# A change to a kernel

A Trainium2 kernel in raw Bass. Each change is traced through the code before it is run; then its result is given, and at the end why.

## The inputs

From the reference program:

~~~python
D_MODEL = 1024
BATCH = 1
SEQ = 256
DEPTH = 2
HEAD_DIM = 64
N_SB_HEADS = 12
SB_WIDTH = N_SB_HEADS * HEAD_DIM
N_MEM_HEADS = 4
MEM_WIDTH = N_MEM_HEADS * HEAD_DIM
MEM_TOKENS = 256
MIX_WIDTH = SB_WIDTH + MEM_WIDTH
POOL_WINDOWS = (2, 4, 8, 16)
N_POOL_GROUPS = len(POOL_WINDOWS)
POOL_WIDTH = SB_WIDTH
POOL_GROUP = POOL_WIDTH // N_POOL_GROUPS
D_FF = -(-8 * D_MODEL // (3 * 256)) * 256
SB_BLOCK = 128
N_A_LAYERS = DEPTH // 2
N_B_LAYERS = DEPTH - N_A_LAYERS
EPS = 1e-6
DEPTH_2 = 1
N_HEADS_A = 8
N_IDX_HEADS = 8
IDX_DIM = 32
TOPK_TOKENS = 256
N_HEADS_B = 8
N_KV_GROUPS_B = 2
HEADS_PER_GROUP = N_HEADS_B // N_KV_GROUPS_B
CMP_BLOCK = 32
CMP_STRIDE = 16
CMP_HIDDEN = 128
SLC_BLOCK = 64
N_SLC_BLOCKS = 16
WINDOW = 512
FORCED_SCORE = 1.0e4
N_BUCKETS = 32
MAX_DISTANCE = 128
D_FF_2 = 4 * D_MODEL
Q_BLOCK_A = 128
Q_BLOCK_B = 64
W_QA = N_HEADS_A * HEAD_DIM
W_KA = HEAD_DIM
W_VA = HEAD_DIM
W_QI = N_IDX_HEADS * IDX_DIM
W_KI = IDX_DIM
W_WI = N_IDX_HEADS
def setup_inputs(seed=0):
    out = dict(first_inputs(seed))
    for name, value in second_inputs(seed + 1).items():
        if name != "x":
            out[name + "_2"] = value
    return out
def setup_inputs(seed=0):
    import zlib
    import numpy as np
    out = dict(_drawn_inputs(seed))
    spreads = {}
    factors = {'mem_norm': 8.0,
     'kv_norm': 2.841,
     'b_norm_mix': 4.897,
     'norm_mix_2': 3.283,
     'cmp_pe_k_2': 8.0,
     'cmp_pe_v_2': 3.078,
     'norm_mlp_2': 3.141,
     'norm_final_2': 2.727}
    for name, (base, spread) in spreads.items():
        noise = np.random.default_rng([zlib.crc32(name.encode()), seed]).standard_normal(out[name].shape)
        drawn = base * np.exp(spread * noise) if base else spread * noise
        out[name] = __import__('jax').numpy.asarray(drawn.astype(out[name].dtype))
    for name, factor in factors.items():
        out[name] = (out[name] * factor).astype(out[name].dtype)
    return out
~~~

## The kernel

This version passes the check below. Parts that the changes do not touch are left out, as marked.

~~~python
import math
from contextlib import ExitStack
import numpy as np
import concourse.bass as bass
from concourse import mybir
S = 256
D = 1024
P = 128
KC = D // P
FF1 = 2816
FF2 = 4096
SB = 768
# ... lines 13 to 23 left out
C_QA, C_KA, C_VA, C_QI, C_KI, C_WI, C_QB, C_KVB, C_GB = 0, 512, 576, 640, 896, 928, 936, 1448, 2216
# ... lines 25 to 32 left out
U0, G0, EMPTIED_BY, PAIR = {}, {}, [], []
# ... lines 34 to 49 left out
def emptied(g, engine):
    return EMPTIED_BY[:g + 1].count(engine)
# ... lines 52 to 61 left out
def build(nc, A):
    fp32, f32r, i32 = mybir.dt.float32, mybir.dt.float32r, mybir.dt.int32
    ACT, ALU, AX = mybir.ActivationFunctionType, mybir.AluOpType, mybir.AxisListType
    ctx = ExitStack()
    with ctx:
# ... lines 67 to 100 left out
        pc = place("pc", 512)
# ... lines 102 to 142 left out
        strip = over("strip", 16 * 384)
# ... lines 144 to 146 left out
        ps = ctx.enter_context(nc.psum_tensor("ps", [P, 8, 512], fp32))
# ... lines 148 to 152 left out
        s_gact, s_gdve = sem("groups_emptied_act"), sem("groups_emptied_dve")
# ... lines 154 to 166 left out
        s_qk, s_qkc = sem("qk_transposed"), sem("qk_copied")
        s_lg, s_m, s_e, s_p = sem("logits"), sem("row_max"), sem("exps"), sem("probs")
# ... lines 169 to 176 left out
        s_x2p, s_x2h, s_x2, s_gel, s_cmpp, s_cmpc = (sem(n) for n in ("cmp_tokens", "cmp_hi", "cmp_lo",
            "cmp_gelu", "cmp_kv", "cmp_kv_copied"))
        s_clr = sem("cmp_logits_read")
        s_uarg, s_tanh = sem("gelu_arg"), sem("gelu_tanh")
        s_clg, s_clm, s_cex, s_cp, s_cpt, s_cptc = (sem(n) for n in ("cmp_logits", "cmp_shifted", "cmp_exps",
# ... lines 182 to 207 left out
        def bank(b, lo=0, hi=512):
            return ps[:, b, lo:hi]
        def both(t, cols, lo, n=512):
# ... lines 211 to 234 left out
        cmx, csum, crec = (tiny[:, 32 + 16 * n:48 + 16 * n] for n in range(3))
# ... lines 236 to 254 left out
        pc_v = pc[:, :].rearrange("p (h n) -> p h n", h=16)[:, :, 0:15]
# ... lines 256 to 278 left out
        def _(sp):
# ... lines 280 to 290 left out
            def load(us, i, src, n=UNIT):
                if not (isinstance(i, int) and us + 4 * i < NRAW):
                    sp.wait_ge(s_mm, 4 * i + us - NRAW + 1)
                sp.dma_start(ring(raw, us)[:, 0:n], src).then_inc(s_raw[us % NRAW], 16)
# ... lines 295 to 341 left out
        def _(pool):
# ... lines 343 to 360 left out
            for n, (rows, part, at) in enumerate(GROUP_PARTS):
                dst, src = (t[rows, :].rearrange("p (z n) -> p z n", z=2)[:, :, lo:lo + 192]
# ... lines 363 to 365 left out
                nc.gpsimd.tensor_copy(dst, src).then_inc(s_gw, 1)
                pool.wait_ge(s_gw, 2 * n + 1)
                nc.gpsimd.tensor_tensor(g_lo[rows, :].rearrange("p (z n) -> p z n", z=2)[:, :, at:at + 192], src,
                                        dst.bitcast(fp32), ALU.subtract).then_inc(s_gw, 1)
# ... lines 370 to 384 left out
            pool.dma_start(strip[:, :].rearrange("p (h c) -> p h c", h=16),
                           bass.AP(A["table"].tensor, 0, [[1, P], [512, 16], [1, 384]])).then_inc(s_strip, 16)
# ... lines 387 to 396 left out
            pool.wait_ge(s_gact, emptied(G0["front"] + 1, "act"))
            copied(X_KC, C_KC + HD, -HD, HD)
            copied(X_VC, C_VC + HD, -HD, HD)
            pool.wait_ge(s_gact, emptied(G0["front"] + 2, "act"))
# ... lines 401 to 403 left out
            pool.wait_ge(s_gact, emptied(G0["front_rest"], "act"))
# ... lines 405 to 418 left out
        def _(act):
# ... lines 420 to 422 left out
            def link(ins):
                chain[0] += 1
                ins.then_inc(s_act, 1)
                act.wait_ge(s_act, chain[0])
# ... lines 427 to 440 left out
            def transposed_hi(k, dsts, banks):
                for r in banks:
                    act.wait_ge(s_tp, 4 * k + r + 1)
                    for j in range(2):
                        for g, hi in dsts:
                            c = 2 * r + j
                            src = bank(4 + r, S * j, S * j + S)
# ... lines 448 to 452 left out
            def enter_norm(norm, prev, set_, dsts, following, rows_first=False, squares_first=False):
# ... lines 454 to 459 left out
                act.wait_ge(s_gdve, emptied(G0[prev], "dve"))
# ... lines 461 to 464 left out
                act.wait_ge(s_gdve, emptied(G0[prev] + 1, "dve"))
# ... lines 466 to 492 left out
            def empty_group(g, view, norm, func=ACT.Copy, hi=512):
# ... lines 494 to 496 left out
                ins.then_inc(s_gact, 1)
# ... lines 498 to 539 left out
            def q_copy(k, dst, b, scale):
                act.wait_ge(s_qk, k)
                A_(dst, bank(b), ACT.Copy, scale=scale).then_inc(s_qkc, 1)
# ... lines 543 to 569 left out
            def corrections(job, counted, bs, b_of):
                if not isinstance(b_of, int) or b_of >= 2:
                    act.wait_ge(s_gdve, emptied(G0[job] - 1, "dve") + b_of - 1)
                A_(slices(slot(mlp_b, bs % 2)), quad_banks(bs % 2, S, 2 * S), ACT.Copy).then_inc(s_cor, 1)
            def gated_act(name, done, norm):
                def body(bs, i, entry=False):
# ... lines 576 to 587 left out
                    A_(h_hi[:, bass.ds(512 * bs + 1024 * i, 512)], slot(mlp_a, bs % 2, 512, 1024), ACT.Copy).then_inc(s_hhi, 1)
# ... lines 589 to 631 left out
            def sb_softplus(p):
                if p == 0:
                    for e in range(2):
                        act.wait_ge(s_abs, e + 1)
                        v = sb_half(sbE, 0, e)
                        link(A_(v, v, ACT.Exp))
# ... lines 638 to 640 left out
                for e in range(2):
# ... lines 642 to 644 left out
                    A_(v, v, ACT.Exp).then_inc(s_act, 1)
# ... lines 646 to 650 left out
            def sb_weights(p):
# ... lines 652 to 654 left out
                A_(sbW[:, 768 * (p % 2):768 * (p % 2) + 768].rearrange("p (z n) -> p z n", z=2),
                   ps[:, SB_BANK[p % 3]:SB_BANK[p % 3] + 2, 0:384], ACT.Exp).then_inc(s_wt, 1)
# ... lines 657 to 688 left out
            act.preload_act_table(ACT.Exp)
# ... lines 690 to 718 left out
            split_hi(U0["front_a"])
# ... lines 720 to 725 left out
            split_hi(U0["front_a"] + 1)
            act.wait_ge(s_gact, emptied(G0["front_rest"], "act"))
            A_(gb.rearrange("p (t n) -> p t n", t=2), both(front, W_FRONT, C_GB, 24), ACT.Exp, scale=-1.0)\
# ... lines 729 to 732 left out
            A_(gth, ga2, ACT.Exp, scale=-2.0).then_inc(s_tanh, 1)
# ... lines 734 to 736 left out
            q_copy(8, ch(TT, 4, 2), 6, HD ** -0.5)
            q_copy(9, ch(TT, 6, 2), 5, HD ** -0.5)
            act.wait_ge(s_cmpp, 1)
            A_(kcmpT, bank(7, 0, 30), ACT.Copy)
            A_(vcmp, bank(7, 128, 256), ACT.Copy).then_inc(s_cmpc, 1)
            split_hi(U0["gates"] + 1)
# ... lines 743 to 750 stand in the diff
                empty_group(G0["gates"] + b, both(gates, 2 * D, 512 * b), "front")
            n, a0 = len(CAUSAL_PAIRS), A0["nsa"]
            for p in range(n + 3):
                if p >= 4 and p % 2 == 0:
                    for end in ends_of(p - 4):
                        pair_hi(end, s_pv, a0 + 2 * p - 4)
                if 2 <= p < n + 2:
                    act.wait_ge(s_pv, a0 + 2 * p - 6)
                    for e in range(2):
                        act.wait_ge(s_pt, a0 + 2 * p - 3 + e)
# ... lines 761 to 763 left out
                if p < n:
                    for e in range(2):
                        a = a0 + 2 * p + e
                        act.wait_ge(s_m, a + 1)
                        for T, (lo, hi) in enumerate(CAUSAL):
                            v = prob_of(p, e, lo, hi)
                            ins = A_(v, v, ACT.Exp, bias=nmax[e][:, T:T + 1], scale=-1.0,
# ... lines 771 to 776 stand in the diff
                    act.wait_ge(s_cpt, 1)
                    A_(pct[:, :], bank(6), ACT.Copy).then_inc(s_cptc, 1)
                if p in GATE_EMPTY:
                    gate_block(GATE_EMPTY[p])
                if p in GATE_SPLIT:
                    split_hi(U0["gates"] + GATE_SPLIT[p])
            act.wait_ge(s_gact, emptied(G0["gates"] + 3, "act"))
# ... lines 784 to 793 left out
            def up2(bs, i, qs=(0, 1)):
# ... lines 795 to 800 left out
                A_(h_hi[:, bass.ds(1024 * bs + 2048 * i, 1024)], slot(mlp_a, bs % 2), ACT.Copy).then_inc(s_hhi, 1)
# ... lines 802 to 831 left out
        def _(dve):
            V = nc.vector
            chain = [0]
            def link(ins):
                chain[0] += 1
                ins.then_inc(s_dve, 1)
                dve.wait_ge(s_dve, chain[0])
            def split_lo(us, i=0, n=UNIT):
                dve.wait_ge(s_hi, us + 1 + 4 * i)
                V.tensor_tensor(ring(w_lo, us)[:, 0:n], ring(raw, us)[:, 0:n],
                                ring(w_hi, us)[:, 0:n].bitcast(fp32), ALU.subtract).then_inc(s_lo, 1)
# ... lines 843 to 848 left out
            def inverse_rms(name, tile=None):
# ... lines 850 to 852 left out
                link(V.scalar_tensor_tensor(v, ssq[:, 0:2][:, at], EPS, ssq[:, 2:4][:, at], ALU.add, ALU.add))
                link(V.tensor_scalar(y.bitcast(i32), v.bitcast(i32), -0.5, float(0x5F3759DF), ALU.mult, ALU.add))
                link(V.scalar_tensor_tensor(g, v, -0.5, y, ALU.mult, ALU.mult))
                for step in range(3):
                    link(V.tensor_tensor(e, g, y, ALU.mult))
                    ins = V.scalar_tensor_tensor(y, e, 1.5, y, ALU.add, ALU.mult)
                    if step < 2:
                        ins.then_inc(s_dve, 1)
                        chain[0] += 1
                        link(V.scalar_tensor_tensor(g, e, 1.5, g, ALU.add, ALU.mult))
                return ins
            def transposed_lo(k, dsts, banks):
                for r in banks:
                    dve.wait_ge(s_nhi, 4 * k + r + 1)
                    for j in range(2):
                        for g, hi, lo in dsts:
                            c = 2 * r + j
                            src, h = bank(4 + r, S * j, S * j + S), ch(hi, c).bitcast(fp32)
                            if g is None:
                                ins = V.tensor_tensor(ch(lo, c), src, h, ALU.subtract)
                            else:
                                ins = V.scalar_tensor_tensor(ch(lo, c), src, gam[:, g + c:g + c + 1], h,
                                                             ALU.mult, ALU.subtract)
# ... lines 876 to 881 left out
            def add_to_x(name, units, nb):
                half_done(name, nb, units)
                if name in ("a_down", "b_down"):
                    for T in range(2):
                        v = tok(x_sb, D, T)[:, 512 * nb:512 * nb + 512]
                        ins = V.scalar_tensor_tensor(v, bank(2 * PAIR[G0[name] + nb] + T), rst[name[0] + "_ffn"][:, T:T + 1], v,
                                                     ALU.mult, ALU.add)
# ... lines 889 to 891 left out
                V.tensor_tensor(v, v, pair_banks(PAIR[G0[name] + nb]), ALU.add).then_inc(s_gdve, 1)
# ... lines 893 to 912 left out
            def pair_lo(end, hi=m_hi, lo=m_lo, his=0):
                o, c = end
                dve.wait_ge(s_ohi, max(o + 1, his))
                V.tensor_tensor(ch(lo, c), out_of(o), ch(hi, c).bitcast(fp32),
                                ALU.subtract).then_inc(s_olo, 1)
# ... lines 918 to 921 left out
            def mem_max(stage, h):
                dve.wait_ge(s_lg, A0[stage] + h + 1)
                V.tensor_reduce(m_max[h], bank(MEM_L[h // 2] + h % 2).rearrange("p (t n) -> p t n", t=2),
                                AX.X, ALU.max, negate=True).then_inc(s_m, 1)
            def mem_norm(stage, h):
                dve.wait_ge(s_e, A0[stage] + h + 1)
                link(V.reciprocal(m_rec[h], m_sum[h]))
# ... lines 929 to 937 left out
            V.memset(pc[:, :], 0.0).then_inc(s_dve, 1)
            chain[0] += 1
            link(V.memset(cw[:, 60:80], 0.0))
            dve.wait_ge(s_idn, 2)
            V.tensor_tensor(stack, ident[0:60, 0:30], ident[0:60, 30:60], ALU.add).then_inc(s_stk, 1)
# ... lines 943 to 950 left out
            def part_lo(n, us=0):
                dve.wait_ge(*((s_hi, us + 1) if n == 3 else (s_inh, 3 * us + n) if us + n else (s_in0, 1)))
                v = slice(UNIT * us + FIRST_PARTS[n], UNIT * us + FIRST_PARTS[n] + 512)
                V.tensor_tensor(w_lo[:, v], raw[:, v], w_hi[:, v].bitcast(fp32), ALU.subtract)\
# ... lines 955 to 985 left out
            dve.wait_ge(s_gdve, emptied(G0["in"] + 1, "dve"))
# ... lines 987 to 1002 left out
            for half in range(2):
                for sums, rows, c0, g in ((SA, slice(0, P), 0, 0), (SA, slice(0, 64), 1, 0),
                                          (SB_, slice(64, P), 1, 1), (SB_, slice(0, P), 2, 1)):
                    c = c0 + 3 * half
                    V.scalar_tensor_tensor(U[rows, c, PAD:], sums[rows, c, PAD:], 1.0 / WINDOWS[g + 2 * half],
                                           U[rows, c, PAD:], ALU.mult, ALU.subtract).then_inc(s_pool, 1)
            def pooled_lo(n):
                dve.wait_ge(s_poolh, n + 1)
                v = slice(3 * S * n, 3 * S * n + 3 * S)
                V.tensor_tensor(pool_lo[:, v].rearrange("p (c n) -> p c n", n=S), U[:, 3 * n:3 * n + 3, PAD:],
                                pool_hi[:, v].rearrange("p (c n) -> p c n", n=S).bitcast(fp32), ALU.subtract)                    .then_inc(s_pooll, 1)
            pooled_lo(0)
            split_lo(U0["mem_b"] + 1)
            def grouped_lo(c):
                dve.wait_ge(s_ghi, c + 1)
                g = 8 * len(GAMMAS) + c
                V.scalar_tensor_tensor(ch(a_lo, c), bank(c % 2, 0, S), gam[:, g:g + 1], ch(a_hi, c).bitcast(fp32),
                                       ALU.mult, ALU.subtract).then_inc(s_glo, 1)
# ... lines 1021 to 1042 left out
            def gated_dve(name, done, norm):
                def body(bs, i, entry=False):
# ... lines 1045 to 1054 left out
                    V.tensor_tensor(slices(t), quad_banks(bs % 2, 0, S), slices(c_), ALU.add).then_inc(s_gdve, 1)
                    dve.wait_ge(s_gdve, emptied(G0[name] - 1, "dve") + b_of + 1)
# ... lines 1057 to 1064 left out
                    cols = bass.ds(512 * bs + 1024 * i, 512)
                    V.tensor_tensor(h_lo[:, cols], h, h_hi[:, cols].bitcast(fp32), ALU.subtract).then_inc(s_hlo, 1)
# ... lines 1067 to 1080 left out
            for c in range(KC):
# ... lines 1082 to 1084 left out
                ins = V.scalar_tensor_tensor(ch(m_lo, c), bank(4 + c // 2, S * (c % 2), S * (c % 2) + S), gam[:, g:g + 1],
                                             ch(m_hi, c).bitcast(fp32), ALU.mult, ALU.subtract)
# ... lines 1087 to 1093 left out
            def queries(nb):
                q = PAIR[G0["q"] + nb]
                V.scalar_tensor_tensor(slices(qTB[:, 1024 * nb:1024 * nb + 1024]), pair_banks(q).rearrange("p b (z n) -> p (b z) n", z=2),
                                       HD ** -0.5, rms_rows.unsqueeze(1).broadcast_to([P, 4, S]), ALU.mult, ALU.mult)\
                    .then_inc(s_gdve, 1)
            dve.wait_ge(s_half, HALF["q"] + 1)
            dve.wait_ge(s_rbq, 1)
            queries(0)
# ... lines 1102 to 1109 left out
            def sb_plus(p, heads=(0, 1)):
                for e in heads:
# ... lines 1112 to 1114 left out
                    V.scalar_tensor_tensor(sb_half(sbL, p, e), bank(SB_BANK[p % 3] + e, 0, 384), 0.0,
                                           sb_half(sbE, p, e), ALU.max, ALU.add).then_inc(s_sbl, 1)
# ... lines 1117 to 1124 left out
            queries(1)
# ... lines 1126 to 1164 left out
            link(inverse_rms("mix2"))
# ... lines 1166 to 1169 left out
            def x2_assemble(n):
                dve.wait_ge(s_x2t, n + 1)
                for par in range(2):
                    for g in range(2):
                        z = S * (g ^ par)
                        src = ps[64 * par:64 * par + 64, 5 + n, z + par:z + par + 1]
                        src = bass.AP(src.tensor, src.offset, [src.ap[0], [2, 16], [16, 15]])
                        pe_ = peT[64 * par:64 * par + 64, 16 * n:16 * n + 1]
                        pe_ = bass.AP(pe_.tensor, pe_.offset, [pe_.ap[0], [1, 16], [0, 15]])
                        dst = pb[64 * par:64 * par + 64, 480 * n:480 * n + 480]\
                            .rearrange("p (j g n) -> p j g n", j=16, g=2)[:, :, g, :]
                        ins = V.tensor_tensor(dst, src, pe_, ALU.add)
                ins.then_inc(s_x2p, 1)
            def x2_lo(n):
                dve.wait_ge(s_x2h, n + 1)
                V.tensor_tensor(x2(n, 1), x2_tokens(n), x2(n, 0).bitcast(fp32), ALU.subtract).then_inc(s_x2, 1)
# ... lines 1186 to 1192 left out
            dve.wait_ge(s_gact, emptied(G0["front"] + 2, "act"))
            V.tensor_scalar(wi.rearrange("p (t n) -> p t n", t=2), both(front, W_FRONT, C_WI, 8), (8 * 32) ** -0.5, None,
                            ALU.mult).then_inc(s_wi, 1)
            split_lo(U0["front_a"])
            def index_sum(h):
                dve.wait_ge(s_rl, h + 1)
                dve.wait_ge(*((s_ac, h) if h else (s_wi, 1)))
                for T, (lo, hi) in enumerate(CAUSAL):
# ... lines 1201 to 1205 left out
                    else:
                        ins = V.scalar_tensor_tensor(s_, r, w, s_, ALU.mult, ALU.add)
# ... lines 1208 to 1212 left out
            split_lo(U0["front_a"] + 1)
            dve.wait_ge(s_gbe, 1)
            link(V.tensor_scalar(gb, gb, -NEG, 1.0, ALU.min, ALU.add))
            V.reciprocal(gb, gb).then_inc(s_gb, 1)
            dve.wait_ge(s_hid, 1)
            link(V.tensor_copy(ga1, bank(7, 0, 60)))
            link(V.tensor_tensor(ga2, ga1, ga1, ALU.mult))
            link(V.tensor_scalar(ga2, ga2, 0.044715, 1.0, ALU.mult, ALU.add))
            link(V.tensor_tensor(ga2, ga2, ga1, ALU.mult))
# ... lines 1222 to 1225 left out
            link(V.tensor_scalar(gth, gth, 1.0, None, ALU.add))
            link(V.reciprocal(gth, gth))
# ... lines 1228 to 1230 left out
            n, a0 = len(CAUSAL_PAIRS), A0["nsa"]
# ... lines 1232 to 1241 left out
                    ins = V.match_replace(sc[:, lo:hi], top8[:, 8 * T:8 * T + 8], sc[:, lo:hi], TAKEN)
                return marked(ins)
            dve.wait_ge(s_strip, 32)
            dve.wait_ge(s_ac, 8)
            for T, (lo, hi) in enumerate(CAUSAL):
                ins = V.tensor_tensor(sc[:, lo:hi], sc[:, lo:hi], caus[:, 256 * T:256 * T + hi - lo], ALU.add)
# ... lines 1248 to 1272 stand in the diff
                link(V.tensor_scalar(csum, csum, 1.0e-30, None, ALU.max))
                link(V.reciprocal(crec, csum))
                dve.wait_ge(s_gb, 1)
                link(V.tensor_tensor(crec.rearrange("p (t n) -> p t n", t=2), crec.rearrange("p (t n) -> p t n", t=2),
                                     gb.rearrange("p (t n) -> p t n", t=2)[:, :, 0:8], ALU.mult))
                V.tensor_tensor(pc_v, pc_v, per_row(crec), ALU.mult).then_inc(s_cp, 1)
            for p in range(n + 3):
                if p >= 4 and p % 2 == 0:
                    ends = ends_of(p - 4)
                    for end in ends:
                        pair_lo(end, his=ends[-1][0] + 1)
                if p < n:
                    u = CAUSAL_PAIRS[p]
                    for e in range(2):
                        a = a0 + 2 * p + e
                        if p >= 2:
# ... lines 1289 to 1295 stand in the diff
                            ins = V.tensor_tensor_reduce(prob_of(p, e, lo, hi), logits_of(p, e, T), b_, -1.0, -NEG,
# ... lines 1297 to 1303 stand in the diff
                        replaced = top_taken(found)
                if p == 1:
                    split_lo(U0["gates"] + 2)
                if p in GATE_SPLIT_LO:
                    split_lo(U0["gates"] + GATE_SPLIT_LO[p])
                if p < n:
                    inverted = []
                    for e in range(2):
                        dve.wait_ge(s_e, a0 + 2 * p + e + 1)
                        inverted.append(marked(V.reciprocal(rrec[e], rsum[e])))
                    for e in range(2):
                        dve.wait_ge(s_dve, inverted[e])
                        for T, (lo, hi) in enumerate(CAUSAL):
                            v, r = prob_of(p, e, lo, hi), rrec[e][:, T:T + 1]
                            if u["gate"] is None:
                                ins = V.tensor_scalar(v, v, r, None, ALU.mult)
                            else:
# ... lines 1321 to 1326 stand in the diff
                    dve.wait_ge(s_dve, replaced)
                    V.tensor_scalar(sel[:, 0:384], sc[:, 0:384], TAKEN, NEG, ALU.not_equal, ALU.mult).then_inc(s_sel, 1)
            gv = gates[:, :].rearrange("p (t n) -> p t n", t=2)
            split_lo(U0["branch_a"])
            split_lo(U0["branch_a"] + 1)
            dve.wait_ge(s_mm, U0["branch_b"] + 2)
            dve.wait_ge(s_sig, 1)
# ... lines 1334 to 1338 left out
            for nb in range(2):
# ... lines 1340 to 1343 left out
                dve.wait_ge(s_gdve, emptied(G0["branch_a"] + nb, "dve"))
                V.tensor_tensor(va, va, vb, ALU.add).then_inc(s_mx, 1)
# ... lines 1346 to 1351 left out
            link(V.tensor_tensor(rms2, rst["mlp2"], rst["mlp2"], ALU.mult))
            def up2(bs, i, qs=(0, 1)):
# ... lines 1354 to 1360 left out
                V.tensor_tensor(slices(t), quad_banks(bs % 2, 0, S), slices(slot(mlp_b, bs % 2)), ALU.add).then_inc(s_gdve, 1)
                dve.wait_ge(s_gdve, emptied(G0["up2"] - 1, "dve") + b_of + 1)
                V.scalar_tensor_tensor(t, t, 0.0, t, ALU.max, ALU.mult).then_inc(s_gh, 1)
                dve.wait_ge(s_hhi, 22 + b_of + 1)
                cols = bass.ds(1024 * bs + 2048 * i, 1024)
                V.tensor_tensor(h_lo[:, cols], t, h_hi[:, cols].bitcast(fp32), ALU.subtract).then_inc(s_hlo, 1)
# ... lines 1367 to 1375 left out
            def last_add(T, n):
                dve.wait_ge(s_last, 2 * T + n + 1)
                lo, hi = LAST_COLUMNS[T][n]
                src = bank(4, 0, 256)
                if n < 2:
                    hi, src = lo + 512, bank(2 * PAIR[G0["down2"] + n] + T)
# ... lines 1382 to 1384 left out
                V.scalar_tensor_tensor(v, src, rms2[:, T:T + 1], v, ALU.mult, ALU.add).then_inc(s_xadd, 1)
# ... lines 1386 to 1390 left out
            def last_mean(T):
                n = len(LAST_COLUMNS[T]) - 1
                dve.wait_ge(s_ssq, NORM["final2"] + 2 * T + n)
                if T:
                    V.scalar_tensor_tensor(var[:, 1:2], last_sum(1, 0), EPS, last_sum(1, 1), ALU.add, ALU.add)\
                        .then_inc(s_mean, 1)
                else:
                    V.tensor_scalar(var[:, 0:1], last_sum(0, 0), EPS, None, ALU.add).then_inc(s_mean, 1)
            def last_rows(T):
# ... lines 1400 to 1403 left out
                link(V.tensor_scalar(e, last_sum(T, n), var[:, T:T + 1], -0.5, ALU.add, ALU.mult))
                dve.wait_ge(s_root, T + 1)
                link(V.reciprocal(g, g))
                link(V.scalar_tensor_tensor(e, e, g, g, ALU.mult, ALU.mult))
                V.scalar_tensor_tensor(y, e, 1.5, g, ALU.add, ALU.mult).then_inc(s_rst, 1)
# ... lines 1409 to 1422 left out
        def _(pe):
            MM = nc.tensor.matmul
# ... lines 1425 to 1427 left out
            def pair_free(g, q):
                before = [h for h in range(g) if q in PAIRS[h]]
                if before:
                    e = EMPTIED_BY[before[-1]]
                    pe.wait_ge(s_gact if e == "act" else s_gdve, emptied(before[-1], e))
            def mult_pieces(us, pieces, parts, first, last, before=None, need=None, inside=None):
                wp = [ring(t, us) for t in (w_hi, w_lo)]
                for n, (c, b, wd, off) in enumerate(pieces):
# ... lines 1436 to 1439 left out
                    for pn, (ap_, wp_) in enumerate(PASSES):
                        if inside and pn == 1:
                            inside()
                        for T in range(2):
                            ins = MM(ps[:, b + T, 0:wd], chT(parts[ap_], c, T), wp[wp_][:, off:off + wd],
# ... lines 1445 to 1450 left out
            def wide_job(name, n, parts, c0=0, before=None, need=None, tail=None, inside=None, between=None,
                         in_parts=False, by_tile=False):
                g = G0[name]
                lim = (c0, c0 + 2 * n - 1)
                def columns(j, nb, ks=(0, 1), inside=None):
                    return mult_pieces(U0[name] + j, [(c0 + 2 * j + k, 2 * PAIR[g + nb], 512, D * k + 512 * nb)
# ... lines 1457 to 1479 left out
                for j in range(first_j, last_j):
# ... lines 1481 to 1483 left out
                    pieces = [(c0 + 2 * j + k, 2 * PAIR[g + nb], 512, D * k + 512 * nb)
# ... lines 1485 to 1499 left out
                if by_tile:
                    for j in (n - 2, n - 1):
                        pe.wait_ge(s_lo, U0[name] + j + 1)
                    for T in range(2):
                        for i, (lo, hi) in enumerate(LAST_COLUMNS[T]):
                            for j in (n - 2, n - 1):
                                for k in range(2):
                                    c = c0 + 2 * j + k
                                    cols = slice(D * k + lo, D * k + hi)
                                    for pn, (ap_, wp_) in enumerate(PASSES):
                                        ins = MM(bank(4 if i == 2 else 2 * PAIR[g + i] + T, 0, hi - lo),
                                                 chT(parts[ap_], c, T),
                                                 ring((w_hi, w_lo)[wp_], U0[name] + j)[:, cols],
                                                 start=(i == 2 and c == c0 + 2 * n - 4 and pn == 0),
# ... lines 1514 to 1547 left out
            def x_flips(prev, nb):
                def call():
                    pe.wait_ge(s_gdve, emptied(G0[prev] + nb, "dve"))
# ... lines 1551 to 1651 left out
            def mem_logits(stage, p, qT, mkT):
                for T in range(2):
                    for e in range(2):
# ... lines 1655 to 1657 left out
                        if T:
                            ins.then_inc(s_lg, 1)
# ... lines 1660 to 1686 left out
            pe.wait_ge(s_gact, emptied(G0["mem_a"], "act"))
            two_chunks(5, mem_keys(0))
            memory_piece(1)
            pe.wait_ge(s_qkc, 1)
# ... lines 1691 to 1764 left out
            def blocks_loop(name, bs, i):
# ... lines 1766 to 1768 left out
                else:
                    pe.wait_ge(s_gdve, emptied(G0[name] - 1, "dve") + b_of - 1)
# ... lines 1771 to 1793 left out
            def b_round(r):
                pe.wait_ge(s_gact, emptied(G0["kv"] + 1, "act"))
                pe.wait_ge(s_qnl, r + 1)
                t, c0 = B_ROUNDS[r]
# ... lines 1798 to 1808 left out
            def query_rows():
                pe.wait_ge(s_qkc, 2)
# ... lines 1811 to 1815 left out
            def sb_scores(p):
# ... lines 1817 to 1832 left out
                for e in range(2):
                    r = slice(64 * e, 64 * e + 64)
                    MM(bank(banks[e], 256, 384), kTB[r, c + P:c + S], qTB[r, c + P:c + S], start=False, stop=False,
                       skip_group_check=True).then_inc(s_z, 1)
            def sb_sums(p):
                for e in range(2):
                    b = SB_BANK[p % 3] + e
                    pe.wait_ge(s_sbl, 2 * p + e + 1)
                    MM(bank(b, 0, 256), sb_tri, sb_half(sbL, p, e, 0, 256), start=False, stop=False,
                       skip_group_check=True)
                    MM(bank(b, 128, 256), sb_ones, sb_half(sbL, p, e, 256, 384), start=False, stop=False,
                       skip_group_check=True)
                    MM(bank(b, 256, 384), sb_tri, sb_half(sbL, p, e, 256, 384), start=False, stop=True,
                       skip_group_check=True).then_inc(s_tri, 1)
            def sb_values(p):
# ... lines 1848 to 1851 left out
                for e in range(2):
                    v0 = SB + HD * (2 * p + e)
                    MM(outs[e], tok(kvB, 2 * SB, 0)[:, v0:v0 + HD], sb_half(sbW, p, e, 0, 256), start=True, stop=False)
                for e in range(2):
                    v0 = SB + HD * (2 * p + e)
                    ins = MM(outs[e][:, P:S], tok(kvB, 2 * SB, 1)[:, v0:v0 + HD], sb_half(sbW, p, e, 256, 384),
# ... lines 1858 to 1885 left out
            pe.wait_ge(s_qkc, 5)
            pe.wait_ge(s_neg, 1)
            pe.wait_ge(s_idr, 1)
            pe.wait_ge(s_gdve, emptied(G0["q"], "dve"))
# ... lines 1890 to 1903 left out
            for p in range(5):
                sb_sums(p)
                if p == 1:
                    pe.wait_ge(s_gdve, emptied(G0["q"] + 1, "dve"))
# ... lines 1908 to 1940 left out
            def flip128(b, col, src, cols, src_col):
                for T in range(2):
                    ins = nc.tensor.transpose(bank(b, col + P * T, col + P * T + P),
                                              src[:, cols * T + src_col:cols * T + src_col + P], ident[:, :])
                return ins
            def cmp_flips():
                pe.wait_ge(s_gact, emptied(G0["front"] + 1, "act"))
# ... lines 1948 to 1955 left out
            def cmp_products(n):
# ... lines 1957 to 1961 left out
                for j in range(16):
                    at = 966 * n + 60 * j
                    ins = MM(ps[0:66, 7, 256 * n:256 * n + 256].rearrange("p (z n) -> p z n", z=2), m_hi[:, at:at + 66],
                             both_halves(us)[:, :, P * j:P * j + P], start=j == 0, stop=j == 15)
                ins.then_inc(s_mm, 1)
            def cmp_hidden():
                pe.wait_ge(s_stk, 1)
                pe.wait_ge(s_acc, 2)
                for n in range(2):
                    for z in range(2):
                        ins = MM(bank(7, 30 * n, 30 * n + 30), acc[:, 256 * n + P * z:256 * n + P * z + P], stack,
                                 start=z == 0, stop=z == 1)
                ins.then_inc(s_hid, 1)
            def index_products(four):
                if four:
                    pe.wait_ge(s_rl, 4)
                    pe.wait_ge(s_gact, emptied(G0["front_rest"], "act"))
                else:
                    pe.wait_ge(s_gact, emptied(G0["front"] + 2, "act"))
                for T, (lo, hi) in enumerate(CAUSAL):
                    for q in range(4):
                        r = slice(32 * q, 32 * q + 32)
                        c0 = S * (8 + four) + P * T
                        ins = MM(bank(INDEX_BANK[4 * four + q], lo, hi), TT[r, c0:c0 + P], TT[r, 11 * S:11 * S + hi - lo],
# ... lines 1986 to 1988 left out
            def queries(b, col):
                two_chunks(b, lambda c, T: tok(front, W_FRONT, T)[:, col + P * c:col + P * c + P])
# ... lines 1991 to 1994 left out
            def index_inputs():
                pe.wait_ge(s_gact, emptied(G0["front"] + 2, "act"))
                pe.wait_ge(s_pec, 1)
                queries(4, C_QI)
# ... lines 1999 to 2002 left out
            def cmp_kv():
                pe.wait_ge(s_gel, 1)
                for q in range(4):
                    MM(ps[32 * q:32 * q + 32, 7, 0:30], w2[:, 32 * (q % 2):32 * (q % 2) + 32], gel[:, 0:30],
                       start=True, stop=True)
                for g in range(2):
                    for q in range(4):
                        ins = MM(ps[32 * q:32 * q + 32, 7, P + HD * g:P + HD * g + HD], cw[:, 30 + 15 * g:62 + 15 * g],
                                 w2[:, HD:2 * HD], start=True, stop=True)
                ins.then_inc(s_cmpp, 1)
            def q_head(slot0, h, T):
                return TT[64 * (h % 2):64 * (h % 2) + 64, S * (slot0 + h // 2) + P * T:S * (slot0 + h // 2) + P * T + P]
            def cmp_logits():
                pe.wait_ge(s_cmpc, 1)
                pe.wait_ge(s_qkc, 9)
                for T in range(2):
# ... lines 2019 to 2025 stand in the diff
                pe.wait_ge(s_cp, 1)
                pe.wait_ge(s_qkc, 12)
                for hh in range(2):
                    for T in range(2):
                        ins = nc.tensor.transpose(bank(6, S * hh + P * T, S * hh + P * T + P),
                                                  pc[:, S * T + P * hh:S * T + P * hh + P], ident[:, :])
                ins.then_inc(s_cpt, 1)
            def front_a_piece(n):
                us, g = U0["front_a"] + n // 4, G0["front_a"]
# ... lines 2035 to 2041 left out
            def gate_piece(n):
                u, k = n // 4, n % 4
                us, g = U0["gates"] + u, G0["gates"] + u // 2
                if n % 8 == 0:
                    group_free(g)
                if k == 0:
                    pe.wait_ge(s_lo, us + 1)
                ins = mult_pieces(us, [(4 * (u % 2) + k, 2 * PAIR[g], 512, 512 * k)], AH, 0, KC - 1)
                if k == 3:
                    ins.then_inc(s_mm, 1)
# ... lines 2052 to 2061 left out
            pe.wait_ge(s_qkc, 7)
# ... lines 2063 to 2071 left out
            queries(6, C_QB)
            front_a_piece(3)
            front_a_piece(4)
            pe.wait_ge(s_rl, 6)
            queries(5, C_QB + 256)
            cmp_kv()
            front_a_piece(5)
# ... lines 2079 to 2092 stand in the diff
                    return MM(logits_of(p, e, T), q_head(u["q"], u["head"] + e, T),
                              TT[64 * e:64 * e + 64, k0:k0 + P * (T + 1)], start=True, stop=True)
                if p % 2 == 0:
                    product(0, 1).then_inc(s_lb, 1)
                    product(1, 0)
                    product(1, 1).then_inc(s_lg, 1)
                    product(0, 0).then_inc(s_lg, 1)
                else:
                    product(0, 0)
                    product(1, 0)
                    product(0, 1).then_inc(s_lg, 1)
                    pe.wait_ge(s_lb, p // 2 + 1)
                    product(1, 1).then_inc(s_lg, 1)
            def pair_transposes(p):
                pe.wait_ge(s_ptc, a0 + 2 * p - 4)
                for e in range(2):
                    pe.wait_ge(s_p, a0 + 2 * p + e + 1)
# ... lines 2110 to 2113 left out
            def pair_values(p):
                u = CAUSAL_PAIRS[p]
                o, v = u["out"], [tok(front, W_FRONT, T)[:, u["v"]:u["v"] + HD] for T in range(2)]
                pe.wait_ge(s_ptc, a0 + 2 * p - 2)
# ... lines 2118 to 2120 left out
                if u["cmp"]:
                    for e in range(2):
                        h = u["head"] + e
                        q0 = 32 * (h % 4)
                        MM(outs[e], vcmp[q0:q0 + 15, HD * (h // 4):HD * (h // 4) + HD],
                           pct[q0:q0 + 15, S * (h // 4):S * (h // 4) + S], start=True, stop=False)
                for e in range(2):
                    MM(outs[e], v[0], probT_of(p, e)[:, 0:S], start=u["first"] and not u["cmp"], stop=False)
                for e in range(2):
# ... lines 2130 to 2150 stand in the diff
            pe.wait_ge(s_cptc, 1)
            pe.wait_ge(s_qkc, 13)
            for p in range(0, n, 2):
                pair_transposes(p)
                gate_piece(8 + 2 * p)
                pair_transposes(p + 1)
                for k in range(3):
                    gate_piece(9 + 2 * p + k)
                pair_values(p)
                pair_values(p + 1)
                if p + 4 < n:
                    pair_logits(p + 4)
                    pair_logits(p + 5)
            pe.wait_ge(s_olo, O0["dsa"])
            pe.wait_ge(s_m, a0 + 2 * n)
            wide_job("branch_b", 2, MH, c0=4)
# ... lines 2167 to 2199 left out
B_ROUNDS = [("k", 0), ("k", 2), ("k", 4), ("m", 0)]
# ... lines 2201 to 2217 left out
CAUSAL_PAIRS = []
# ... lines 2219 to 2310 left out
~~~

## The check

Each version is built for the chip and then run in the instruction-level simulator with its race detector on. The run must end, and the outputs must be finite and agree with the reference within bounds. A version can fail by a data race, a semaphore race, a deadlock, NaN or inf, wrong values, a read of memory that it has not written, or a refusal by the build. The simulator fills memory that was never written with NaN and refuses most reads of bytes that still belong to an earlier tile.

## Change 1, to the kernel above

~~~diff
--- before.py
+++ after.py
@@ -743,8 +743,6 @@
             q_copy(10, ch(TT, 12, 2), 4, 1.0)
             front_block("front_a", 0, U0["front_a"] + 2, 0)
             q_copy(11, ch(TT, 14, 2), 7, 1.0)
-            act.wait_ge(s_clm, 1)
-            A_(pc_v, pc_v, ACT.Exp).then_inc(s_cex, 1)
             split_hi(U0["gates"] + 2)
             def gate_block(b):
                 act.wait_ge(s_mm, U0["gates"] + 2 * b + 2)
@@ -771,6 +769,8 @@
                                      accum_out=rsum[e][:, T:T + 1])
                         ins.then_inc(s_e, 1)
                 if p == 0:
+                    act.wait_ge(s_clm, 1)
+                    A_(pc_v, pc_v, ACT.Exp).then_inc(s_cex, 1)
                     q_copy(12, ch(TT, 0, 2), 6, HD ** -0.5)
                 if p == 1:
                     q_copy(13, ch(TT, 2, 2), 7, HD ** -0.5)
@@ -1248,25 +1248,26 @@
             ins.then_inc(s_cau, 1)
             split_lo(U0["gates"])
             split_lo(U0["gates"] + 1)
-            dve.wait_ge(s_clg, 1)
-            for T in range(2):
-                for odd in range(2):
-                    v = pc[:, 256 * T:256 * T + 256].rearrange("p (h z n) -> p h z n", h=4, z=2)[:, :, odd, 0:15]
-                    at = (8 + odd) * 384 + 224 + 128 * T
-                    b_ = strip[:, at:at + 1]
-                    b_ = bass.AP(b_.tensor, b_.offset, [b_.ap[0], [768, 4], [-16, 15]])
-                    src = bank(5 + odd, 60 * T, 60 * T + 60).rearrange("p (h n) -> p h n", h=4)
-                    ins = V.tensor_tensor(v, src, b_, ALU.add)
-            ins.then_inc(s_clr, 1)
-            dve.wait_ge(s_clr, 1)
-            def per_row(t):
-                return bass.AP(t.tensor, t.offset, [t.ap[0], [1, 16], [0, 15]])
-            link(V.tensor_reduce(cmx, pc_v, AX.X, ALU.max))
-            link(V.tensor_scalar(cmx, cmx, -1.0e20, None, ALU.max))
-            V.tensor_tensor(pc_v, pc_v, per_row(cmx), ALU.subtract).then_inc(s_clm, 1)
             dve.wait_ge(s_cau, 1)
             for _k in range(TOPS_AHEAD):
                 replaced = top_taken(top_found())
+            def per_row(t):
+                return bass.AP(t.tensor, t.offset, [t.ap[0], [1, 16], [0, 15]])
+            def cmp_shift():
+                dve.wait_ge(s_clg, 1)
+                for T in range(2):
+                    for odd in range(2):
+                        v = pc[:, 256 * T:256 * T + 256].rearrange("p (h z n) -> p h z n", h=4, z=2)[:, :, odd, 0:15]
+                        at = (8 + odd) * 384 + 224 + 128 * T
+                        b_ = strip[:, at:at + 1]
+                        b_ = bass.AP(b_.tensor, b_.offset, [b_.ap[0], [768, 4], [-16, 15]])
+                        src = bank(6 + odd, 60 * T, 60 * T + 60).rearrange("p (h n) -> p h n", h=4)
+                        ins = V.tensor_tensor(v, src, b_, ALU.add)
+                ins.then_inc(s_clr, 1)
+                dve.wait_ge(s_clr, 1)
+                link(V.tensor_reduce(cmx, pc_v, AX.X, ALU.max))
+                link(V.tensor_scalar(cmx, cmx, -1.0e20, None, ALU.max))
+                V.tensor_tensor(pc_v, pc_v, per_row(cmx), ALU.subtract).then_inc(s_clm, 1)
             def cmp_norm():
                 dve.wait_ge(s_cex, 1)
                 link(V.tensor_reduce(csum, pc_v, AX.X, ALU.add))
@@ -1289,7 +1290,7 @@
                             dve.wait_ge(s_pt, a - 3)
                         if u["sel"]:
                             dve.wait_ge(s_selb, u["bias"] + e + 1)
-                        dve.wait_ge(s_lg, a0 + 2 * (p if p < 2 else p | 1) + 2)
+                        dve.wait_ge(s_lg, a0 + 2 * (p | 1) + 2)
                         for T, (lo, hi) in enumerate(CAUSAL):
                             b0 = 384 * (u["bias"] + e) + TABLE_J0 + 128 * T
                             b_ = sel_strip(u["bias"] + e, lo, hi) if u["sel"] else strip[:, b0:b0 - (hi - lo):-1]
@@ -1297,7 +1298,7 @@
                                                          ALU.add, ALU.min, nmax[e][:, T:T + 1])
                         ins.then_inc(s_m, 1)
                 if p == 0:
-                    cmp_norm()
+                    cmp_shift()
                 for k in range(TOP_STEPS.get(p, 0)):
                     found = top_found()
                     if k + 1 < TOP_STEPS[p]:
@@ -1321,6 +1322,8 @@
                                 g = 24 * T + u["gate"] + e
                                 ins = V.tensor_scalar(v, v, r, gb[:, g:g + 1], ALU.mult, ALU.mult)
                         ins.then_inc(s_p, 1)
+                if p == 0:
+                    cmp_norm()
                 if p in TOP_STEPS:
                     replaced = top_taken(found)
                 if p == max(TOP_STEPS):
@@ -2019,7 +2022,7 @@
                     for h in range(8):
                         c0 = 60 * T + 15 * (h // 2)
                         r = slice(64 * (h % 2), 64 * (h % 2) + 64)
-                        ins = MM(bank(5 + h % 2, c0, c0 + 15), q_head(4, h, T),
+                        ins = MM(bank(6 + h % 2, c0, c0 + 15), q_head(4, h, T),
                                  kcmpT[r, 15 * (h // 4):15 * (h // 4) + 15], start=True, stop=True)
                 ins.then_inc(s_clg, 1)
             def cmp_transposes():
@@ -2079,14 +2082,14 @@
             pe.wait_ge(s_rl, 8)
             keys(4, C_KS, X_KS, 5)
             front_a_piece(6)
-            cmp_logits()
             front_a_piece(7)
+            pe.wait_ge(s_cmpc, 1)
             keys(7, C_KW, X_KW, 6)
             pe.wait_ge(s_idr, 1)
             n, a0 = len(CAUSAL_PAIRS), A0["nsa"]
             def pair_logits(p):
                 u = CAUSAL_PAIRS[p]
-                if p < 2 or p % 2 == 0:
+                if p % 2 == 0:
                     pe.wait_ge(s_m, a0 + 2 * p)
                 def product(e, T):
                     k0 = S * u["k"][e]
@@ -2130,21 +2133,21 @@
                     MM(outs[e][:, P:S], v[1], probT_of(p, e)[:, S:S + P], start=False, stop=u["last"])\
                         .then_inc(s_pv, 1)
             gate_piece(0)
-            pe.wait_ge(s_clr, 1)
-            pe.wait_ge(s_qkc, 10)
-            pe.wait_ge(s_gact, emptied(G0["front_a"], "act"))
-            pair_logits(0)
             gate_piece(1)
             gate_piece(2)
-            queries(6, C_QA)
+            pe.wait_ge(s_gact, emptied(G0["front_a"], "act"))
             pe.wait_ge(s_qkc, 11)
+            cmp_logits()
+            pair_logits(0)
             pair_logits(1)
             gate_piece(3)
             gate_piece(4)
+            pe.wait_ge(s_clr, 1)
+            queries(6, C_QA)
+            gate_piece(5)
             queries(7, C_QA + 256)
-            gate_piece(5)
+            gate_piece(6)
             cmp_transposes()
-            gate_piece(6)
             gate_piece(7)
             pair_logits(2)
             pair_logits(3)
~~~

### Trace

1. The hunks in order.
 - ACT: the wait on `s_clm` and the compressed `Exp` over `pc_v` (increments `s_cex`) leave the place before `split_hi(U0["gates"] + 2)`. They go into the pair loop at `p == 0`, after the pair-0 exps and before `q_copy(12, ...)`.
 - DVE: the compressed add, max and subtract become `cmp_shift()`, now reading banks 6 and 7 instead of 5 and 6. It is called at p == 0 after the pair-0 reduces. `top_taken(top_found())` now runs first.
 - DVE: the `s_lg` wait becomes `2 * (p | 1) + 2` for every p.
 - DVE: `cmp_norm()` moves after the pair-0 probability multiply.
 - PE: `cmp_logits` writes banks 6 and 7.
 - PE: `cmp_logits()` leaves its place before `front_a_piece(7)`, and `pe.wait_ge(s_cmpc, 1)` precedes `keys(7, ...)`.
 - PE: `pair_logits` waits on `s_m` for every even p.
 - PE: the sequence of gate pieces, queries, logits and transposes is reordered.

2. PE order after the change: `keys(4)`, `front_a_piece(6)`, `front_a_piece(7)`, wait `s_cmpc`, `keys(7)`, `gate_piece(0..2)`, wait `s_gact` front_a, wait `s_qkc` 11, `cmp_logits`, `pair_logits(0)`, `pair_logits(1)`, `gate_piece(3)`, `(4)`, wait `s_clr`, `queries(6)`, `gate_piece(5)`, `queries(7)`, `gate_piece(6)`, `cmp_transposes`, `gate_piece(7)`, `pair_logits(2)`, `(3)`.

3. Bank 7 before `keys(7)`: `cmp_kv` wrote it and ACT reads it in `A_(kcmpT, bank(7, 0, 30), ...)` and the `vcmp` copy, the latter incrementing `s_cmpc`. The old wait sat inside `cmp_logits`, before `keys(7)`; the added `pe.wait_ge(s_cmpc, 1)` keeps it. This closes.

4. Banks 6 and 7 at `cmp_logits`: bank 6 held `queries(6, C_QB)`, emptied by `q_copy(8, ..., 6)`; bank 7 held `keys(7)`, emptied by `q_copy(11, ..., 7)`. Does `s_qkc >= 11` cover both? `q_copy(k)` is the k-th by its `wait_ge(s_qk, k)`, and copies 1 to 7 precede. If the numbers start at 1, copy 11 finishing makes the count 11; if they start at 0, copy 11 makes it 12. The old code read bank 7's replacement with `pe.wait_ge(s_qkc, 11)` before `queries(6)`, then issued `queries(7)` straight after. The `cmp_transposes` wait of 12 precedes overwriting bank 6 after `q_copy(12, ..., 6)`, so copy 12 gives count 12, and copy 11 gives 11. Bank 7 is empty, and the earlier copies are also done, ACT being FIFO.

5. Pair logits banks. `logits_of` is left out. In the old code `pair_logits(0)` waited `s_clr`, `s_qkc` 10 and front_a emptied, so it used banks among 4, 5 and those of front_a. `s_qkc` 10 releases bank 4 and `s_clr` released bank 5. Pair 1 was issued after `queries(6)` was written into bank 6 and before `queries(7)`, with no wait for `s_qkc` 12. So pair 1 cannot use bank 6. Could it use bank 7? It waited for 11, and then `queries(7)` was issued without any wait on pair 1's readers, so it does not use 7 either. The logits therefore lie outside 6 and 7, and new `cmp_logits` does not overlap them.

6. Bank 5 before `pair_logits(0)`: it held `queries(5)` emptied by copy 9, covered by 11. The old `s_clr` wait for bank 5 is not needed, as compressed logits no longer use it. Front_a group emptied: the wait remains. Closed.

7. The shared-bank protocol. Even pairs issue `product(0,1)` with `s_lb`, `product(1,0)`, `product(1,1)` with `s_lg`, `product(0,0)` with `s_lg`; odd pairs then finish with two more `s_lg`. Does DVE read a bank while PE writes the odd pair into it? The wait `2 * (p | 1) + 2` gives a0+4 for p=0 and 1: both pairs complete before pair 0's read. The old exception for p<2 gave a0+2 and a0+4, with `pair_logits(1)` waiting `s_m` a0+2. The new `if p % 2 == 0` drops the p=1 wait; PE must not wait on `s_m` there, since DVE needs pair 1's logits. Pair 0 waits `s_m >= a0`. Consistent with the steady form for p≥2.

8. `s_lb` for p=1: `pe.wait_ge(s_lb, 1)`; pair 0's `product(0, 1)` increments it earlier. PE FIFO means satisfied. No cycle.

9. Deadlock search. PE at `cmp_logits` needs copy 11, which needs ACT to pass `front_block("front_a", ...)`, whose source pieces 0 to 7 are issued earlier, and `keys(7)`, also earlier. ACT then runs `split_hi(gates+2)` with its ring wait, and reaches p=0: exps wait `s_m`. DVE: `s_cau`, top, pair 0 reduces wait `s_lg` a0+4. PE issues through `pair_logits(1)`. Needs gate_piece(0..2), whose `s_lo` wait is on `U0["gates"]`: the DVE split_lo(gates) precedes. OK.

10. Does `split_hi(gates+2)` or a GATE item need gate pieces later on PE? The ring depth is in the left-out lines. `split_hi(U0["gates"] + 2)` needs slot reuse by an earlier unit's matmuls; if w_hi has few slots it would wait on a `s_mm` for front_a units or gates+0. Old PE at that point had gate 0 to 2 issued and blocked on `s_qkc` 11, met by earlier ACT work; afterwards pieces 3 and 4 issued without needing ACT beyond that. New: pieces 3 and 4 follow `pair_logits(1)` with no ACT wait after copy 11. So gates+0 completes (piece 3), before the `s_clr` wait. DVE's split_lo(gates+1) gates piece 4 and is before. Fine.

11. Then PE waits `s_clr`, set in DVE's `cmp_shift` after pair 0 reduces; its `s_clg` is from `cmp_logits`. DVE continues to `s_clm`. ACT: pair 0 exps, `s_clm`, compressed Exp, `q_copy(12)` needs queries(6) after `s_clr`. DVE at p=0: TOP_STEPS, then waits `s_e` for pair 0 (available), multiplies with `gb`, then `cmp_norm` waits `s_cex`, available. `s_cp` then. PE: `queries(7)` before `gate_piece(6)`, then `cmp_transposes` waits `s_cp` and `s_qkc` 12; ACT copy 12 is unblocked.

12. Bank 7 for `queries(7)`: last reader was DVE's add, covered by `s_clr`. `queries(7)` consumed by copy 13 at p=1. `cmp_transposes` into bank 6 after copy 12. The ACT `s_cpt` copy sits in the p region after; its printed order is q_copy 13 at p == 1 and then `s_cptc`. PE needs `s_m >= a0+4` for `pair_logits(2)`: DVE at p=1 reduces; no PE dependency. Good.

13. `gate_piece(5)`, `(6)` wait `s_lo` for gates+1 only, done. Gate group banks: group 0 uses a PAIR; could it be 6/7? Pieces 0 to 2 came before queries(6) in old code too, held across bank 6 and 7 use, so it is neither.

14. DVE chain: `replaced` and `found` use marked counts. Does `cmp_shift`'s link break `marked`? `link` increments `chain[0]`; waits for `replaced` are on absolute counts. `top_found` orders after `replaced` presumably through a wait. `cmp_norm`'s links between `found` and `top_taken(found)` now add counts, but wait_ge of an earlier count stays valid. `marked` increments trail in order; DVE completes in order.

15. `dve.wait_ge(s_clr, 1)` covers the read of `pc_v`; but the exp reads `pc_v` after `s_clm`. `strip` was waited via `s_strip` 32 earlier. `cmx`, `csum` unaffected. `cmp_norm` waits `s_gb` and links its operations. Pair 0 multiply reading `gb`: in the old order `cmp_norm` first waited `s_gb, 1` before any gated multiply. Now pair 0's `tensor_scalar(v, v, r, gb[...])` runs before that wait. Does anything else cover `gb`'s `V.reciprocal(gb, gb).then_inc(s_gb, 1)`? Same engine, many linked instructions later: `link(V.tensor_copy(ga1...))` raises `s_dve`, which is waited. The Trainium skill on VectorE says a same-engine read-after-write without semaphore can be stale and one intervening op removes it, but a detector wants a wait. DVE's queue is strict FIFO, and later `s_dve` waits on later instructions imply the earlier instruction completed if completion is in order; a detector may count this.

16. Does another wait close it transitively? PE or ACT waits on `s_gb` are not printed. Whether pair 0 is gated depends on `u["gate"]`, left out; `u["gate"] is None` is possible. CAUSAL_PAIRS starts with head slots after `queries(6, C_QB)`, since pair 0 is issued before `queries(6, C_QA)`, so pair 0 is an NSA pair, likely gated. The reciprocal is followed by `wait_ge(s_hid)` and a linked chain on the same strict-FIFO engine, each link waiting for its own completion. The file itself leans on in-order completion: `transposed_lo` and `cmp_shift` increment only on the last of several instructions, and `s_clr` on the last of four adds covers all four. So a wait on a later DVE completion covers the reciprocal.

17. `sum` of accesses on the `pc` tile: memset pads preserved; `cmp_transposes` reads the whole of `pc` after `s_cp`. `pct` copy waits `s_cpt`. Unchanged.

18. The riskiest new accesses are `cmp_logits` in bank 7, closed by `pe.wait_ge(s_qkc, 11)`, and the pair-0 read of `gb`, closed by later linked DVE completions. No failing line is found; the forecast is that the version passes.

Verdict before the run: it passes the check (chance of passing: 77 in 100).

### Result

The version passed the check.

## Why change 1 passed

A near version failed with a data race:

~~~text
PsumBankConflict: PSUM bank conflict (core 0): PE WRITE(ps) and the earlier Activation READ(ps) both use PSUM bank 7, partitions 0-31, and nothing orders them: the earlier instruction is Activation instruction #379 and engine PE is only synchronized with Activation instructions through #374.
Prior Instruction I-1403 : ACT Activation out=[dt.float32@cw_71_set+290:[[736, 128], [1, 128]]] in=[dt.float32@ps_set+3712:[[4096, 128], [1, 128]], 0, 1, 0] func=ActivationFunctionType.Copy  update:S[cmp_kv_copied]++1
[cut]
~~~

From that version to this one:

~~~diff
--- before.py
+++ after.py
@@ -2084,4 +2084,5 @@
             front_a_piece(6)
             front_a_piece(7)
+            pe.wait_ge(s_cmpc, 1)
             keys(7, C_KW, X_KW, 6)
             pe.wait_ge(s_idr, 1)
~~~

The easiest break is `keys(7, C_KW, X_KW, 6)`. `cmp_kv()` leaves its products in PSUM bank 7, and ACT reads them with `A_(kcmpT, bank(7, 0, 30), ACT.Copy)` and `A_(vcmp, bank(7, 128, 256), ACT.Copy).then_inc(s_cmpc, 1)`. Before the change `cmp_logits()`, which opens with `pe.wait_ge(s_cmpc, 1)`, stood ahead of `keys(7, ...)`. The change moves it behind, so the wait is repeated on its own before `keys(7, ...)`.

The near version differs only by that line. Its message reports a PE write against an ACT read in bank 7, updating `cmp_kv_copied`. The read's offset 3712 is 7 * 512 + 128, with 128 columns: the `vcmp` copy. PE is synchronized only through Activation instruction #374, and the read is #379. The message does not name the PE instruction; it is likely a matmul of `keys(7, ...)`.

The deciding rule comes from the message and agrees with the Trainium skill's PSUM page: two engines may not use the same bank and quadrant unless ordered.

The later `cmp_logits` write to bank 7 follows `pe.wait_ge(s_qkc, 11)`, so copy 11 has emptied it. `queries(7, C_QA + 256)` follows `pe.wait_ge(s_clr, 1)`, so the DVE adds have read it.

On a chip. No chip run of this version is shown, and a pass in the simulator leaves that open.

The trace in hindsight. The forecast was right. Step 3 decided it: it names the bank 7 readers and the added `s_cmpc` wait. Step 18 then ranks `cmp_logits` as riskiest, not `keys(7, ...)`.

Step 4 is false in "`pe.wait_ge(s_qkc, 11)` before `queries(6)`": the old order was `queries(6, C_QA)`, then that wait, then `pair_logits(1)`. Its "straight after" is false too: `pair_logits(1)`, `gate_piece(3)` and `gate_piece(4)` stood between that wait and `queries(7, C_QA + 256)`. Step 13 is false in "`gate_piece(5)`, `(6)` wait `s_lo`": the wait needs k == 0, and these pieces have k = 1 and 2; piece 4 waits.

Step 5 infers the left-out `logits_of`; step 10 rests on left-out ring waits, step 14 on a presumed wait, step 16 on an unprinted gate. The pass settles for the checker that banks, `gb` and progress are in order.

To carry over. When a block that opens with a semaphore wait is moved later on its engine, list what the code it used to precede overwrites, and check that this wait, or an equivalent, still stands before that code.
